# Rework of the background job generator that pre-builds output-projection operands (S parts and weight sums) during the second half's projection steps

A Trainium2 kernel in Tile, reviewed for correctness before it was run.

## The reference

~~~python
import math
import jax, jax.numpy as jnp
from jax import lax
import numpy as np
D_MODEL = 1024
BATCH = 1
SEQ = 2048
DEPTH = 1
EXPAND = 2
D_MIX = EXPAND * D_MODEL
D_CONV = D_MIX // 2
D_LRU = D_MIX - D_CONV
N_CONV_HEADS = 8
N_LRU_HEADS = 16
LRU_HEAD_DIM = D_LRU // N_LRU_HEADS
SHORT_CONV_WIDTH = 3
LRU_CONV_WIDTH = 4
RG_LRU_C = 8.0
RMS_EPS = 1e-6
IN_COLS = 4 * D_CONV + 2 * D_LRU
kernel_name = "hymba_shortconv_rglru_hybrid"
def rms_norm(x, g):
    xf = x.astype(jnp.float32)
    xf = xf * lax.rsqrt(jnp.mean(xf * xf, axis=-1, keepdims=True) + RMS_EPS)
    return xf.astype(x.dtype) * g
def headwise_rms_norm(y, n_heads, g):
    b, s, d = y.shape
    yh = y.reshape(b, s, n_heads, d // n_heads).astype(jnp.float32)
    yh = yh * lax.rsqrt(jnp.mean(yh * yh, axis=-1, keepdims=True) + RMS_EPS)
    return yh.reshape(b, s, d).astype(y.dtype) * g
def causal_depthwise_conv(u, w):
    k_width = w.shape[0]
    s = u.shape[1]
    up = jnp.pad(u, ((0, 0), (k_width - 1, 0), (0, 0)))
    out = up[:, 0:s, :] * w[0]
    for k in range(1, k_width):
        out = out + up[:, k:k + s, :] * w[k]
    return out
def short_conv_mixer(b_gate, c_gate, x_in, conv_w):
    return b_gate * causal_depthwise_conv(c_gate * x_in, conv_w)
def _lru_combine(left, right):
    a1, b1 = left
    a2, b2 = right
    return a1 * a2, a2 * b1 + b2
def rg_lru_mixer(x_in, conv_w, conv_b, w_a, b_a, w_i, b_i, lam):
    bsz, s, d = x_in.shape
    u = causal_depthwise_conv(x_in, conv_w) + conv_b
    uh = u.reshape(bsz, s, N_LRU_HEADS, LRU_HEAD_DIM)
    r = jax.nn.sigmoid(jnp.einsum('bshd,hde->bshe', uh, w_a).reshape(bsz, s, d) + b_a)
    i = jax.nn.sigmoid(jnp.einsum('bshd,hde->bshe', uh, w_i).reshape(bsz, s, d) + b_i)
    log_a = RG_LRU_C * r.astype(jnp.float32) * jax.nn.log_sigmoid(lam.astype(jnp.float32))
    a = jnp.exp(log_a)
    mult = jnp.sqrt(-jnp.expm1(2.0 * log_a))
    drive = mult * (i * u).astype(jnp.float32)
    _, h = lax.associative_scan(_lru_combine, (a, drive), axis=1)
    return h.astype(x_in.dtype)
def setup_inputs(seed: int = 0) -> dict:
    key = jax.random.key(seed)
    ks = jax.random.split(key, 16)
    f32 = jnp.float32
    x = jax.random.normal(ks[0], (BATCH, SEQ, D_MODEL), f32)
    ln_g = 1.0 + 0.02 * jax.random.normal(ks[1], (D_MODEL,), f32)
    w_in = jax.random.normal(ks[2], (D_MODEL, IN_COLS), f32) * D_MODEL ** -0.5
    conv_w = jax.random.normal(ks[3], (SHORT_CONV_WIDTH, D_CONV), f32) * SHORT_CONV_WIDTH ** -0.5
    lru_conv_w = jax.random.normal(ks[4], (LRU_CONV_WIDTH, D_LRU), f32) * LRU_CONV_WIDTH ** -0.5
    lru_conv_b = 0.02 * jax.random.normal(ks[5], (D_LRU,), f32)
    w_a = jax.random.normal(ks[6], (N_LRU_HEADS, LRU_HEAD_DIM, LRU_HEAD_DIM), f32) * LRU_HEAD_DIM ** -0.5
    b_a = 0.02 * jax.random.normal(ks[7], (D_LRU,), f32)
    w_i = jax.random.normal(ks[8], (N_LRU_HEADS, LRU_HEAD_DIM, LRU_HEAD_DIM), f32) * LRU_HEAD_DIM ** -0.5
    b_i = 0.02 * jax.random.normal(ks[9], (D_LRU,), f32)
    a_init = jax.random.uniform(ks[10], (D_LRU,), f32, minval=0.9, maxval=0.999)
    lam = jnp.log(a_init) - jnp.log1p(-a_init)
    conv_out_g = 1.0 + 0.02 * jax.random.normal(ks[11], (D_CONV,), f32)
    lru_out_g = 1.0 + 0.02 * jax.random.normal(ks[12], (D_LRU,), f32)
    w_out = jax.random.normal(ks[13], (D_MIX, D_MODEL), f32) * D_MIX ** -0.5
    final_g = 1.0 + 0.02 * jax.random.normal(ks[14], (D_MODEL,), f32)
    return {"x": x, "ln_g": ln_g, "w_in": w_in, "conv_w": conv_w,
            "lru_conv_w": lru_conv_w, "lru_conv_b": lru_conv_b,
            "w_a": w_a, "b_a": b_a, "w_i": w_i, "b_i": b_i, "lam": lam,
            "conv_out_g": conv_out_g, "lru_out_g": lru_out_g,
            "w_out": w_out, "final_g": final_g}
def reference(x, ln_g, w_in, conv_w, lru_conv_w, lru_conv_b, w_a, b_a, w_i, b_i,
              lam, conv_out_g, lru_out_g, w_out, final_g):
    h = x
    for _ in range(DEPTH):
        xn = rms_norm(h, ln_g)
        proj = jnp.einsum('bsd,de->bse', xn, w_in)
        splits = [D_CONV, 2 * D_CONV, 3 * D_CONV, 4 * D_CONV, 4 * D_CONV + D_LRU]
        b_gate, c_gate, x_conv, g_conv, x_lru, g_lru = jnp.split(proj, splits, axis=-1)
        y_conv = short_conv_mixer(b_gate, c_gate, x_conv, conv_w)
        y_conv = headwise_rms_norm(y_conv, N_CONV_HEADS, conv_out_g) * jax.nn.silu(g_conv)
        y_lru = rg_lru_mixer(x_lru, lru_conv_w, lru_conv_b, w_a, b_a, w_i, b_i, lam)
        y_lru = headwise_rms_norm(y_lru, N_LRU_HEADS, lru_out_g) * jax.nn.silu(g_lru)
        y = jnp.concatenate([y_conv, y_lru], axis=-1)
        h = h + jnp.einsum('bse,ed->bsd', y, w_out)
    return rms_norm(h, final_g)
_drawn_inputs = setup_inputs
def setup_inputs(seed=0):
    import zlib
    import numpy as np
    out = dict(_drawn_inputs(seed))
    spreads = {}
    factors = {'ln_g': 2.87,
     'b_a': 8.0,
     'b_i': 8.0,
     'conv_out_g': 32.34,
     'lru_out_g': 32.691,
     'final_g': 8.26,
     'lru_conv_b': 3.058}
    for name, (base, spread) in spreads.items():
        noise = np.random.default_rng([zlib.crc32(name.encode()), seed]).standard_normal(out[name].shape)
        drawn = base * np.exp(spread * noise) if base else spread * noise
        out[name] = __import__('jax').numpy.asarray(drawn.astype(out[name].dtype))
    for name, factor in factors.items():
        out[name] = (out[name] * factor).astype(out[name].dtype)
    return out
~~~

## The kernel before

This version deadlocked:

~~~text
DeadlockException: Deadlock detected!
Tile traw_9002 (needed by I-9003, InstDMACopy from kernel.py::354) is waiting for a slot of tag 'raw' of pool 'rawp' (bufs=8); all of that tag's slots are held by raw_8852, raw_8853, raw_8854, raw_8855, traw_8979, traw_8980, traw_8981, traw_8982.
Tile s_9151 (needed by I-9152, InstDMACopy from kernel.py::169) is waiting for a slot of tag 's' (without tag= or offset=, a tile's tag is its name) of pool 'sset' (bufs=7); all of that tag's slots are held by s_8725, s_8750, s_8785, s_8820, s_8868, s_8897, s_8935.
Tile xr_9208 (needed by I-9209, InstDMACopy from kernel.py::637) is waiting for a slot of tag 'ig' of pool 'work' (bufs=2); all of that tag's slots are held by xr_9058, xr_9060.
Tile fg_10289 (needed by I-10290, InstDMACopy from kernel.py::632) is waiting for a slot of tag 't' of pool 'work' (bufs=1); all of that tag's slots are held by t_8720.
If the tiles on a line above must be live at the same time, raise bufs= for their tag or give some of them another tag.
  line 1052, in kernel: with tile.TileContext(nc) as tc:
~~~

Parts that the change does not touch are left out, as marked.

~~~python
from contextlib import ExitStack
import numpy as np
import concourse.bass as bass
import concourse.bacc as bacc
import concourse.tile as tile
from concourse import mybir
from concourse.bass_utils import run_bass_kernel_spmd
from concourse.masks import make_identity
from concourse._compat import with_exitstack
F32 = mybir.dt.float32
F32R = mybir.dt.float32r
AF = mybir.ActivationFunctionType
ALU = mybir.AluOpType
P = 128
D = 1024
S = 2048
C = 512
NC = S // C
NB = C // P
KT = D // P
EPS = 1e-6
PE = mybir.EngineType.PE
R = 64
LN_G, CW, LW, LB, BA, BI, CG, LG = 0, 8, 32, 64, 72, 80, 88, 96
NPAR = 104
GB, GC, GX, GG, GLX, GLG = 0, 8, 16, 24, 32, 40
@with_exitstack
def hymba_kernel(ctx: ExitStack, tc: tile.TileContext, x, xt, w_in, par, lamc, w_gate, w_out, final_g, out):
    nc = tc.nc
    tp_ = ctx.enter_context(tc.tile_pool(name="tset", bufs=1))
    sp = ctx.enter_context(tc.tile_pool(name="sset", bufs=7))
    rawp = ctx.enter_context(tc.tile_pool(name="rawp", bufs=8))
    work = ctx.enter_context(tc.tile_pool(name="work", bufs=1))
    const = ctx.enter_context(tc.tile_pool(name="const", bufs=1))
    small = ctx.enter_context(tc.tile_pool(name="small", bufs=1))
    psu = ctx.enter_context(tc.tile_pool(name="psu", bufs=5, space=bass.MemoryType.PSUM))
    pss = ctx.enter_context(tc.tile_pool(name="pss", bufs=2, space=bass.MemoryType.PSUM))
    psn = ctx.enter_context(tc.tile_pool(name="psn", bufs=1, space=bass.MemoryType.PSUM))
    dram = ctx.enter_context(tc.tile_pool(name="dram", bufs=1, space=bass.MemoryType.DRAM))
    yd = [dram.tile([NB, P, 2 * KT, P], F32, name=f"yd{c}") for c in range(NC)]
    rsd = [dram.tile([NB, 3 * KT, P], F32, name=f"rsd{c}") for c in range(NC)]
    rsx = [dram.tile([NB, P], F32, name=f"rsx{c}") for c in range(2)]
    xnd = [dram.tile([KT, P, C], F32, name=f"xnd{c}") for c in range(2)]
    sd = [dram.tile([7, P, 2, C], F32, name=f"sd{n}") for n in range(3 * KT)]
    so = {(ph, m): dram.tile([7, P, 2, C], F32, name=f"so{ph}{m}") for ph in range(2) for m in range(NB)}
    td = {(t, j): dram.tile([4, P, C], F32, name=f"td{t}{j}") for t in (2, 3) for j in range(NB)}
    od = [dram.tile([P, D], F32, name=f"od{b}") for b in range(S // P)]
    def wt(tag, name, n=2 * C, dt=F32, bufs=1):
        return work.tile([P, n], dt, tag=tag, bufs=bufs, name=name)
    IG, O2, HL = 2, 2, 4
    def piece(name):
        return rawp.tile([P, C], F32, tag="raw", name=name)
    def aux(name):
        return small.tile([P, C], F32, tag="aux", bufs=4, name=name)
# ... lines 55 to 57 left out
    for b in range(NB):
        nc.sync.dma_start(x0[b], x[b * P:(b + 1) * P, :])
    pt = const.tile([P, NPAR], F32, name="pt")
    nc.scalar.dma_start(pt, par)
    ident = const.tile([P, P], F32, name="ident")
    make_identity(nc, ident)
    eps = const.tile([P, 1], F32, name="eps")
    nc.vector.memset(eps, EPS)
    warm = const.tile([P, 1], F32, name="warm")
    nc.scalar.activation(out=warm, in_=eps, func=AF.Exp)
    lam = const.tile([P, KT], F32, name="lam")
    nc.scalar.dma_start(lam, lamc)
    sel = const.tile([P, 3 * R], F32R, name="sel")
# ... lines 71 to 74 left out
    inv_hd = const.tile([R, 1], F32, name="inv_hd")
# ... lines 76 to 78 left out
    hx = const.tile([P, KT, 4], F32, name="hx")
    hp = const.tile([P, KT, 2], F32, name="hp")
    hl = const.tile([P, KT], F32, name="hl")
    klam = const.tile([P, KT], F32, name="klam")
    nklam = const.tile([P, KT], F32, name="nklam")
    def make_klam():
        w = [small.tile([P, KT], F32, tag=f"kl{j}", name="kl") for j in range(4)]
# ... lines 86 to 115 left out
    def tick():
# ... lines 117 to 120 left out
        for item in now:
            for f in item[1]:
                f()
        if work_on[0] is not None and next(work_on[0], 0) == 0:
            work_on[0] = None
    def tt(out, a, b, op, eng=None):
        (eng or nc.vector).tensor_tensor(out=out, in0=a, in1=b, op=op)
    def low(v, hl, eng=None):
        tt(hl[1], v, hl[0].bitcast(F32), ALU.subtract, eng)
    def s_tile(dst, i):
        t = sp.tile([P, 2, C], F32R, tag="s", name="s")
        dst[i] = (t[:, 0, :], t[:, 1, :])
        return t
    def s_plan(n, r, dst):
        a11, a12, a21, a22 = r
        t, tiles = {}, {}
        def add(i):
# ... lines 138 to 140 left out
            elif i == 1:
                t[1] = aux("s2")
                tt(t[1], t[2], a11, ALU.subtract)
            elif i == 3:
                tt(a21, a11, a21, ALU.subtract)
            else:
                tt(t[1], a12, t[1], ALU.subtract)
        def val(i):
            return {0: a11, 1: t.get(1), 2: t.get(2), 3: a21, 4: a12, 5: t.get(1), 6: a22}[i]
# ... lines 150 to 152 left out
        def lo(i, eng=None):
            low(val(i), dst[i], eng)
            if PLAIN <= n < 3 * KT:
                at(2 if eng else 1, lambda: nc.sync.dma_start(sd[n][i], tiles[i].bitcast(F32)))
        g = nc.gpsimd if n < 3 * KT else None
        return [lambda: (add(2), add(1)),
# ... lines 159 to 164 left out
                lambda: (hi(6), lo(6, g), lo(5))]
    def s_loads(src, dst):
        def one(i):
            tile_ = s_tile(dst, i)
            nc.sync.dma_start(tile_.bitcast(F32), src[i])
        return [lambda: None] + [lambda i=i: one(i) for i in ORDER]
    PLAIN = 3
    ORDER = (0, 1, 3, 2, 4, 5, 6)
    def t_tile(dst, i, j):
        hi = tp_.tile([P, C], F32R, tag=f"th{i}{j}", name="th")
        lo = tp_.tile([P, C], F32R, tag=f"tl{i}{j}", name="tl")
        return hi, lo
    class TPrep:
        def __init__(self, j, r, dst):
            self.j, self.r, self.dst, self.t = j, r, dst, {}
        def add(self, i):
            b11, b12, b21, b22 = (self.r.get(n) for n in range(4))
            t = self.t
            if i == 2:
                t[2] = aux("t1")
                tt(t[2], b12, b11, ALU.subtract)
            elif i == 1:
                t[1] = aux("t2")
                tt(t[1], b22, t[2], ALU.subtract)
            elif i == 3:
                tt(b12, b22, b12, ALU.subtract)
            else:
                tt(t[1], b21, t[1], ALU.subtract)
        def whole(self):
            b11, b12, b21, b22 = (self.r[n] for n in range(4))
            self.t = {1: b22, 2: b11, 6: b21}
            for i in (0, 5, 4):
                self.hi(i)
            self.lo(0)
            tt(b11, b12, b11, ALU.subtract)
            self.lo(5)
            tt(b12, b22, b12, ALU.subtract)
            self.hi(2)
            self.hi(3)
            tt(b22, b22, b11, ALU.subtract)
            self.hi(1)
            self.lo(4)
            self.lo(1)
            tt(b21, b21, b22, ALU.subtract)
            self.hi(6, b21)
            self.lo(3)
            self.lo(2)
            self.lo(6, None, b21)
        def val(self, i):
            b11, b12, b21, b22 = (self.r.get(n) for n in range(4))
            return {0: b11, 1: self.t.get(1), 2: self.t.get(2), 3: b12, 4: b21, 5: b22,
                    6: self.t.get(1)}[i]
        def hi(self, i, v=None):
            self.dst[i, self.j] = hl = t_tile(self.dst, i, self.j)
            nc.scalar.copy(hl[0], self.val(i) if v is None else v)
        def lo(self, i, eng=None, v=None):
            low(self.val(i) if v is None else v, self.dst[i, self.j], eng)
    steps = [(kind, 0, k) for k in range(KT) for kind in "lab"]
    steps += [(kind, 1, k) for k in (1, 0, *range(2, KT)) for kind in "lab"]
    steps += [("o", ph, m) for ph in range(2) for m in range(KT)]
    cols = {"l": (GLX, GLG), "a": (GC, GX), "b": (GB, GG)}
    def set_of(n):
        kind, h, _ = steps[n]
        return h + (2 if kind == "o" else 0)
    def opens(n):
        return n > 0 and set_of(n) != set_of(n - 1)
    def load_z(h, m, zr, wait):
        r = [piece("raw") for _ in range(4)]
        fs = []
        for i in range(2):
            c, b = divmod(2 * m + i, NB)
            assert c < 2 or normed
            zz_, zq_ = [], []
            z2 = wt(("u", "r")[i], "zr") if zr else None
            for q in range(2):
                zz = r[2 * i + q].rearrange("p (k t) -> p k t", k=NB)
                zq = z2[:, q * C:(q + 1) * C] if zr else piece("zr")
                k0 = (1 - h) * KT + q * NB
                nc.sync.dma_start(zz, yd[c][b, :, k0:k0 + NB, :])
                zq = zq.rearrange("p (k t) -> p k t", k=NB)
                if h == 1:
                    nc.sync.dma_start(zq, rsd[c][b:b + 1, k0:k0 + NB, :].broadcast_to((P, NB, P)))
                else:
                    nc.sync.dma_start(zq[:64], rsd[c][b:b + 1, k0:k0 + NB, :].broadcast_to((64, NB, P)))
                    k0 += KT
                    nc.sync.dma_start(zq[64:], rsd[c][b:b + 1, k0:k0 + NB, :].broadcast_to((64, NB, P)))
                fs.append(lambda zz=zz, zq=zq: tt(zz, zz, zq, ALU.mult))
        if wait is not None:
            for i in range(2):
                at(max(wait + i, 1), *fs[2 * i:2 * i + 2])
        return r, fs
    def load_s(n, d=2):
        kind, h, k = steps[n]
        if kind == "o":
            return load_z(h, k, True, d)[0]
        r = [piece("raw") for _ in range(4)]
        r[1], r[2] = r[2], r[1]
        for i in range(2):
            for q in range(2):
                nc.sync.dma_start(r[2 * i + q], w_in[cols[kind][i] + k, q])
        return r
    hlc = [0]
    def hl_tile(name, n=1):
        hlc[0] += n
        return [wt("hl", name, dt=F32R, bufs=HL) for _ in range(n)]
    def hl_done(n):
        hlc[0] -= n
    place = [0]
    made = set()
    CUR = [0]
    def may():
        p = place[0]
        if 8 <= p <= 12:
            return False
        return hlc[0] < (2 if p >= 20 or p <= 2 else 4)
    def w_blocks(t, j):
        k = j + (3 - t) * KT
        return [w_out[(k + i * NB) * P:(k + i * NB + 1) * P, q * C:(q + 1) * C]
                for i in range(2) for q in range(2)]
    def jobs():
        tjobs = [(t, j) for t in (2, 3) for j in range(NB)]
        for ph, m in ((0, 0), (0, 1), (1, 0), (1, 1), (0, 2), (0, 3), (1, 2), (1, 3)):
            if place[0] is None:
                return
            (a11, a12, a21, a22), fs = load_z(ph, m, False, None)
            yield
            yield
            for f in fs[:2]:
                f()
            yield
            for f in fs[2:]:
                f()
            yield
            x_ = aux("s3")
            tt(x_, a11, a21, ALU.subtract)
            tt(a21, a21, a22, ALU.add)
            tj = tjobs.pop(0)
            b = [piece("traw") for _ in range(4)]
            for n, src in enumerate(w_blocks(*tj)):
                nc.sync.dma_start(b[n], src)
            def sums():
                b11, b12, b21, b22 = b
                tt(b11, b12, b11, ALU.subtract)
                tt(b12, b22, b12, ALU.subtract)
            def more():
                b11, b12, b21, b22 = b
                tt(b22, b22, b11, ALU.subtract)
                tt(b21, b21, b22, ALU.subtract)
                for n, v in enumerate((b22, b11, b12, b21)):
                    nc.sync.dma_start(td[tj][n], v)
            prev = None
            nothing = lambda: None
            items = [(0, a11, lambda: tt(a11, a21, a11, ALU.subtract)), (3, x_, nothing), (2, a21, nothing),
                     (1, a11, nothing), (4, a12, lambda: tt(a12, a12, a11, ALU.subtract)),
                     (6, a22, nothing), (5, a12, nothing)]
            for n, (i, v, after) in enumerate(items):
                if prev:
                    prev()
                    prev = None
                if n == 2:
                    sums()
                if n == 3:
                    more()
                while not may():
                    yield
                t, = hl_tile("so")
                nc.scalar.copy(t[:, 0:C], v)
                def prev(t=t, i=i, v=v, after=after):
                    tt(t[:, C:2 * C], v, t[:, 0:C].bitcast(F32), ALU.subtract)
                    after()
                    at(1, lambda: nc.sync.dma_start(
                        so[ph, m][i], t.bitcast(F32).rearrange("p (h c) -> p h c", h=2)))
                    at(2, lambda: hl_done(1))
                yield
            prev()
            made.add((ph, m)); print("MADE", ph, m, CUR)
    class TParts:
        def __init__(self, t, dst):
            self.t, self.dst, self.r = t, dst, {}
            self.order = [(i, j) for i in ORDER for j in range(2)]
            self.order += [(i, j) for j in (2, 3) for i in ORDER]
            self.loaded = self.split = 0
        def load(self, n):
            for i, j in self.order[self.loaded:n]:
                w = w_blocks(self.t, j)
                src = {0: w[0], 4: w[2], 5: w[3]}.get(i)
                if src is None:
                    src = td[self.t, j][(1, 2, 3, 6).index(i)]
                self.r[i, j] = piece("traw")
                nc.sync.dma_start(self.r[i, j], src)
            self.loaded = max(n, self.loaded)
        def parts(self, n):
            todo = self.order[self.split:n]
            for q in range(0, len(todo), 2):
                for i, j in todo[q:q + 2]:
                    self.dst[i, j] = t_tile(self.dst, i, j)
                    nc.scalar.copy(self.dst[i, j][0], self.r[i, j])
                for i, j in todo[q:q + 2]:
                    low(self.r[i, j], self.dst[i, j])
                self.split += len(todo[q:q + 2])
                self.load(min(28, self.split + 6))
    def load_t(j, r, only=range(4)):
        for n in only:
            i, q = ((0, 0), (0, 1), (1, 1), (1, 0))[n]
            kt = j + i * NB
            r[2 * i + q] = piece("traw")
            nc.sync.dma_start(r[2 * i + q], xnd[q][kt])
    def rstd(rs, ss):
        nc.scalar.activation(out=rs, in_=ss, func=AF.Sqrt, scale=1.0 / D, bias=eps)
        nc.vector.reciprocal(out=rs, in_=rs)
    def norm_rows(b):
        junk = sp.tile([P, D], F32, tag="s", name="junk")
        ss = small.tile([P, 1], F32, tag="ss", bufs=4, name="ss")
        rs = small.tile([P, 1], F32, tag="rs", bufs=4, name="rs")
        nc.scalar.activation(out=junk, in_=x0[b], func=AF.Square, accum_out=ss)
        rstd(rs, ss)
        nc.vector.tensor_scalar(out=x0[b], in0=x0[b], scalar1=rs, scalar2=0.0,
                                op0=ALU.mult, op1=ALU.add)
    def turn(c, kt, dst, act):
        pool, tag = ((pss, "s"), (psu, "u"))[act]
        tp = pool.tile([P, C], F32, tag=tag, name="tp")
        for b in range(NB):
            nc.tensor.transpose(tp[:, b * P:(b + 1) * P], x0[c * NB + b][:, kt * P:(kt + 1) * P], ident)
        g = pt[:, LN_G + kt:LN_G + kt + 1]
        if act:
            nc.scalar.activation(out=dst, in_=tp, func=AF.Copy, scale=g)
        else:
            nc.vector.tensor_scalar(out=dst, in0=tp, scalar1=g, scalar2=None, op0=ALU.mult)
    def second_half():
        rs = [small.tile([P, NB], F32, tag="rs4", bufs=2, name="rs4") for _ in range(2)]
        def rows(c, b, ss):
            t = wt("hl", "xrow", bufs=HL)
            r0 = ((2 + c) * NB + b) * P
            nc.sync.dma_start(t, x[r0:r0 + P, :])
            at(3, lambda: nc.scalar.activation(out=t, in_=t, func=AF.Square, accum_out=ss[:, b:b + 1]))
        def root(c, ss):
            nc.scalar.activation(out=rs[c], in_=ss, func=AF.Sqrt, scale=1.0 / D, bias=eps)
            at(1, lambda: nc.vector.reciprocal(out=rs[c], in_=rs[c]))
            at(2, lambda: nc.sync.dma_start(rsx[c].rearrange("b p -> p b"), rs[c]))
        def cols(c, kt):
            t2 = wt("hl", "xcol", bufs=HL)
            rb, t = t2[:, 0:C], t2[:, C:2 * C]
            nc.sync.dma_start(rb.rearrange("p (b q) -> p b q", b=NB),
                              rsx[c].rearrange("(o b) p -> o b p", o=1).broadcast_to((P, NB, P)))
            nc.sync.dma_start(t, xt[kt * P:(kt + 1) * P, (2 + c) * C:(3 + c) * C])
            at(3, lambda: nc.vector.scalar_tensor_tensor(
                out=t, in0=t, scalar=pt[:, LN_G + kt:LN_G + kt + 1], in1=rb,
                op0=ALU.mult, op1=ALU.mult))
            at(4, lambda: nc.sync.dma_start(xnd[c][kt], t))
        free = [21 * k + s + 2 for k in range(KT) for s in (2, 15, 17, 20) if 21 * k + s > 20]
        ss = [small.tile([P, NB], F32, tag="ss4", bufs=2, name="ss4") for _ in range(2)]
        for c in range(2):
            for b in range(NB):
                at(free.pop(0) - 7, lambda c=c, b=b: rows(c, b, ss[c]))
            at(free[0] - 6, lambda c=c: root(c, ss[c]))
        for c in range(2):
            for kt in range(KT):
                at(free.pop(1) - 7, lambda c=c, kt=kt: cols(c, kt))
    norm_ps = [None, 0]
    normed = []
    def head_norms(h):
        rs = aux("hn")[:R]
        nc.scalar.activation(out=rs, in_=norm_ps[0], func=AF.Sqrt, scale=inv_hd, bias=eps[:R])
        at(1, lambda: nc.vector.reciprocal(out=rs, in_=rs))
        def store():
            for i in range(2):
                nc.sync.dma_start(rsd[2 * h + i].rearrange("b h t -> h b t"),
                                  rs[32 * i:32 * i + 3 * KT, :].rearrange("h (b t) -> h b t", b=NB))
            normed.extend([h] * h)
        at(3, store)
    def head_sums(h, qh, ql, col, row):
        if norm_ps[1] == 0:
            norm_ps[0] = psn.tile([P, C], F32, tag="norm", name="norm_ps")[:R]
# ... lines 438 to 446 left out
    def finish(d0, h, kt, y, sil, gain, col, row):
# ... lines 448 to 451 left out
        def store():
            for i in range(2):
                nc.sync.dma_start(yd[2 * h + i][:, :, kt, :].rearrange("b p t -> p b t"),
                                  sil[:, i * C:(i + 1) * C].rearrange("p (b t) -> p b t", b=NB))
        def f2():
# ... lines 457 to 459 left out
        def f3():
            v["ql"], = hl_tile("ql")
            tt(v["ql"], y, v["qh"].bitcast(F32), ALU.subtract)
        at(d0, f1)
        at(d0 + 1, store)
# ... lines 465 to 475 left out
    def load_gate_w(k):
        bd = aux("bd")[:, 0:2 * P].rearrange("p (h m) -> p h m", h=2)
        bh = small.tile([P, 2, P], F32R, tag="bh", name="bh")
        bl = small.tile([P, 2, P], F32R, tag="bl", name="bl")
        nc.sync.dma_start(bd, w_gate[k])
        def part():
            nc.gpsimd.tensor_scalar(out=bh, in0=bd, scalar1=1.0, scalar2=0.0, op0=ALU.mult, op1=ALU.add)
            nc.gpsimd.tensor_tensor(out=bl, in0=bd, in1=bh.bitcast(F32), op=ALU.subtract)
        at(3, part)
        return bh, bl
    LO, HI = slice(0, 64), slice(64, P)
    N2 = 2 * C
    def lru(h, k, late=0):
# ... lines 489 to 506 left out
        def sth():
            v["st"] = st = hl_tile("st", 2)
            at(6, lambda: hl_done(2))
            for j, hi in enumerate((LO, HI)):
                nc.scalar.copy(st[j][hi], v["u"][hi])
        def stl():
            st = v["st"]
            for j, (hi, lo) in enumerate(((LO, HI), (HI, LO))):
                tt(st[j][lo], v["u"][hi], st[j][hi].bitcast(F32), ALU.subtract)
        def gates(i):
            sl = slice(i * C, (i + 1) * C)
# ... lines 518 to 520 left out
            for j in range(2):
                ps.append(pss.tile([P, C], F32, tag="s", name="gate"))
# ... lines 523 to 525 left out
        def sigs(i):
            sl = slice(i * C, (i + 1) * C)
            for j, (hi, lo) in enumerate(((LO, HI), (HI, LO))):
                for g_, src, bias in ((v["r"], hi, BA), (v["i"], lo, BI)):
                    nc.scalar.activation(out=g_[hi, sl], in_=v["ps"][j][src], func=AF.Sigmoid,
                                         bias=pt[src, bias + k:bias + k + 1])
        def s0():
            tt(v["u"], v["i"], v["u"], ALU.mult)
# ... lines 534 to 569 left out
    def combine(dst, bank, other):
        if other is None:
            nc.scalar.copy(dst, bank)
        else:
# ... lines 574 to 605 left out
    def conv_b(h, k):
        g = wt("o2", "gb", bufs=O2)
        def put(which, bank, other):
            t = tcur["t"]
            if which == 11 and other is None:
                tt(t[:, 0:C], bank, t[:, 0:C], ALU.mult)
            elif which == 11:
                tt(other, bank, other, ALU.add)
                tt(t[:, 0:C], other, t[:, 0:C], ALU.mult)
            elif which == 12 and other is None:
                tt(t[:, C:N2], bank, t[:, C:N2], ALU.mult)
            elif which == 12:
# ... lines 618 to 626 left out
    def outp(ph, m):
        ob = [wt("o2", "ob", bufs=O2) for _ in range(2)]
        xr = {}
        if ph == 1 and m == 0:
            fg[0] = wt("t", "fg")
            nc.sync.dma_start(fg[0], final_g.rearrange("(o d) -> o d", o=1).broadcast_to((P, D)))
        def load():
            for i in range(2):
                tb = 2 * m + i
                xr[i] = wt("ig", "xr", bufs=IG)
                nc.sync.dma_start(xr[i], x[tb * P:(tb + 1) * P, :] if ph == 0 else od[tb])
        at(6 if m == 0 else 3, load)
        last = ph == 1 and m == KT - 1
        def fin(i):
            tb = 2 * m + i
            if ph == 0:
                at(1, lambda: tt(xr[i], xr[i], ob[i], ALU.add))
                at(2, lambda: nc.sync.dma_start(od[tb], xr[i]))
                return
            ss = small.tile([P, 2], F32, tag="ss", bufs=4, name="ss")
            rs = small.tile([P, 1], F32, tag="rs", bufs=4, name="rs")
# ... lines 648 to 650 left out
            def f2():
                nc.vector.reciprocal(out=rs, in_=rs)
                nc.vector.scalar_tensor_tensor(out=ob[i], in0=ob[i], scalar=rs, in1=fg[0],
                                               op0=ALU.mult, op1=ALU.mult)
                nc.sync.dma_start(out[tb * P:(tb + 1) * P, :], ob[i])
            if last and i == 1:
                for d in (1, 0):
# ... lines 658 to 662 left out
                for d in range(2):
                    ds_ = slice(d * C, (d + 1) * C)
                    nc.vector.scalar_tensor_tensor(out=ob[i][:, ds_], in0=ob[i][:, ds_], scalar=rs,
                                                   in1=fg[0][:, ds_], op0=ALU.mult, op1=ALU.mult)
                    (nc.sync, nc.scalar)[d].dma_start(out[tb * P:(tb + 1) * P, ds_], ob[i][:, ds_])
                return
            if last:
# ... lines 670 to 690 left out
        return put
    def mm(bank, S_, T_, i, j, start, stop, more=False, k=None):
        sh, sl = S_[i]
        th, tl = T_[i if k is None else k, j]
        js = slice(j * P, (j + 1) * P)
        for n, (a, b) in enumerate(((sh, th), (sh, tl), (sl, th))):
            nc.tensor.matmul(bank, a[:, js], b, start=start and n == 0, stop=stop and n == 2,
                             skip_group_check=more)
    def bank(s=False):
        if s:
            return pss.tile([P, C], F32, tag="s", name="bank")
        return psu.tile([P, C], F32, tag="u", name="bank")
    def sm(tag):
        return small.tile([P, C], F32, tag=tag, name=tag)
    N = len(steps)
    T = {}
# ... lines 707 to 709 left out
    def load_next(n, d=2):
        if n < N:
            Sn[n] = {}
            kind, h, k = steps[n]
            src = None
            if kind == "o":
                src = so[h, k] if (h, k) in made else None
            elif h == 1 and k > 0:
                src = sd[3 * k + "lab".index(kind)]
            plan[n] = s_loads(src, Sn[n]) if src is not None else s_plan(n, load_s(n, d), Sn[n])
    def prep(n, s):
        if n < N:
            plan[n][s]()
    ENG = mybir.EngineType
    g = nc.gpsimd
    with tc.manual_schedule(engines={ENG.PE, ENG.Activation, ENG.DVE, ENG.Pool}):
        make_klam()
        Wr = [load_s(0)]
        for b in range(NB, 2 * NB):
            nc.sync.dma_start(x0[b], x[b * P:(b + 1) * P, :])
        Wr.append(load_s(1))
        for b in range(NB):
            norm_rows(b)
        Sp = [{} for _ in range(PLAIN)]
        def s_hi(m, i, cast=None):
            s_tile(Sp[m], i)
            if cast is None:
                nc.scalar.copy(Sp[m][i][0], Wr[m][i])
            else:
# ... lines 739 to 742 left out
        Tp = [TPrep(j, tr[j], T) for j in range(NB)]
        raw0 = [wt("hl", "traw", bufs=HL) for _ in range(NB)]
        def first(j):
            for i in range(2):
# ... lines 747 to 772 left out
        def second(j):
            for n, tag in ((1, "tl6"), (3, "th6")):
                tr[j][n] = tp_.tile([P, C], F32, tag=f"{tag}{j}", name="traw")
# ... lines 776 to 791 left out
                put(11, c11, None)
                put(21, c21, None)
            for cc, aa in ((c12, 0), (c22, 2)):
                mm(cc, Sp[0], T, aa, j, j == 0, False, k=3)
                mm(cc, Sp[0], T, aa + 1, j, False, j == NB - 1, k=5)
        Wr.append(load_s(2))
        put(22, c22, None)
        put(12, c12, None)
        s_hi(1, 3)
        s_lo(1, 3)
        second_half()
        bits = []
        def bit(j):
            b11, b12, b21, b22 = (tr[j][n] for n in range(4))
            def split(i, v, eng=None):
                T[i, j] = t_tile(T, i, j)
                nc.scalar.copy(T[i, j][0], v)
                low(v, T[i, j], eng)
            return [lambda: tt(b11, b12, b11, ALU.subtract),
                    lambda: (tt(b12, b22, b12, ALU.subtract), split(2, b11, g)),
                    lambda: tt(b22, b22, b11, ALU.subtract),
                    lambda: (split(1, b22), last(j))]
        t6 = {}
        def last(j):
            t6[j] = aux("t6") if j == 3 else sm(("q1", "u2", "rr")[j])
            tt(t6[j], tr[j][2], tr[j][3], ALU.subtract)
        for j in range(NB):
            bits += bit(j)
        def do_bits(n):
            for f in bits[:n]:
                f()
            del bits[:n]
        def plain(m, order, after):
            cc = {}
            for s, which in enumerate(order):
                cc[which] = bank()
                aa, (ku, kl) = (0, 2)[which // 10 - 1], ((0, 4), (3, 5))[which % 10 - 1]
                for part in range(2):
                    tick()
                    after(2 * s + part)
                    for j in range(NB):
                        mm(cc[which], Sp[m], T, aa + part, j, part == 0 and j == 0,
                           part == 1 and j == NB - 1, k=(ku, kl)[part])
                yield which, cc[which]
        def after1(s):
            do_bits(2)
            if s in (2, 3):
                s_hi(2, s)
                s_lo(2, s, g)
            if s == 5:
                s_hi(2, 0)
                s_lo(2, 0)
            if s == 7:
                s_hi(2, 1)
                s_lo(2, 1)
        put = conv_a(0, 0)
        kept = {}
        for which, b in plain(1, (11, 12, 22, 21), after1):
            if which == 12:
                kept[12] = b
            else:
                put(which, b, None)
            if which == 22:
                put(12, kept[12], None)
        load_next(3)
        def after2(s):
            do_bits(2)
            if s in (1, 2, 3, 4, 6, 7):
                prep(3, (0, 1, 2, 3, 0, 4, 5)[s - 1])
            if s >= 4:
                j = s - 4
                T[3, j] = t_tile(T, 3, j)
                nc.scalar.copy(T[3, j][0], tr[j][1])
                low(tr[j][1], T[3, j])
                T[6, j] = t_tile(T, 6, j)
                nc.scalar.copy(T[6, j][0], t6[j])
                low(t6[j], T[6, j])
        put = conv_b(0, 0)
        for which, b in plain(2, (22, 12, 11, 21), after2):
            put(which, b, None)
        load_next(4)
        pend = Tq = None
        for n in range(PLAIN, N):
            kind, h, k = steps[n]
            S_ = Sn[n]
            jm = set_of(n) != set_of(n - 1)
            last = n + 1 == N
            new = not last and set_of(n + 1) != set_of(n)
            soon = n + 2 < N and set_of(n + 2) != set_of(n + 1)
            put = consumer[kind](h, k)
            CUR[:] = [n]
            if n == 10 * KT // 2 - 10:
                work_on[0] = jobs()
            if jm:
                bk = {}
                for j in range(NB):
                    place[0] = 2 * j
                    tick()
                    if j < 3:
                        tick()
                    if j == 0:
                        prep(n, 7)
                    if Tq is not None and j < 3:
                        Tq.parts((14, 21, 28)[j])
                    elif j == 0:
                        Tp[0].hi(6)
                        Tp[0].lo(6)
                        load_t(2, Tp[2].r)
                    elif j == 1:
                        load_t(3, Tp[3].r)
                    if Tq is None and j < 3:
                        Tp[j + 1].whole()
                    if j == 2:
                        load_next(n + 1, 0)
                    if j == 3:
                        prep(n + 1, 0)
                    for i in ORDER[:6]:
                        if j == 0:
                            bk[i] = bank(s=i == 2)
                        mm(bk[i], S_, T, i, j, j == 0, j == NB - 1)
                q1, u2, rr = sm("q1"), sm("u2"), sm("rr")
                nc.scalar.copy(q1, bk[0])
                prep(n + 1, 1)
                prep(n + 1, 2)
                tt(u2, bk[1], q1, ALU.add)
                prep(n + 1, 3)
                tt(rr, bk[2], u2, ALU.add)
                tt(u2, bk[3], u2, ALU.add)
                prep(n + 1, 4)
                put(11, bk[4], q1)
                put(22, bk[3], rr)
                put(12, bk[5], rr)
                prep(n + 1, 5)
                load_next(n + 2, 1)
                pend = (S_, None, put, u2)
                continue
            bk = {}
            for s in range(8 if new or last else 7):
                i = ((0, 6) + ORDER[1:])[s]
                place[0] = {"l": 0, "a": 7, "b": 14}.get(kind, 0) + s
                tick()
                if not opens(n):
                    if s == 0:
                        prep(n, 6)
                    elif s == 2:
                        prep(n, 7)
                if s > 0:
                    prep(n + 1, s - 1)
                if s == 3 and not new:
                    load_next(n + 2)
                nx = set_of(n + 2 if soon else n + 1) if soon or new else 0
                if soon and s == 3:
                    T2 = {}
                if nx == 1:
                    if soon and s == 4:
                        Tp = [TPrep(q, {}, T2) for q in range(NB)]
                        load_t(0, Tp[0].r)
                    if new:
                        if s == 1:
                            Tp[0].hi(0)
                            Tp[0].lo(0)
                        elif s == 2:
                            for q in (2, 1, 3):
                                Tp[0].add(q)
                        elif s == 3:
                            load_t(1, Tp[1].r)
                            Tp[0].hi(1)
                        elif s == 4:
                            Tp[0].hi(3)
                            Tp[0].lo(1)
                        elif s == 5:
                            Tp[0].hi(2)
                            Tp[0].lo(3)
                            Tp[0].add(6)
                        elif s == 6:
                            Tp[0].hi(4)
                            Tp[0].lo(4)
                            Tp[0].lo(2)
                        elif s == 7:
                            Tp[0].hi(5)
                            Tp[0].lo(5)
                elif nx:
# ... lines 974 to 978 left out
                if s == 1:
                    if pend is not None:
                        S6, B, put0, u20 = pend
                        alone = B is None
                        if alone:
                            B = bank()
# ... lines 985 to 1011 left out
            if new:
                T = T2
# ... lines 1014 to 1017 left out
_OUT_SHAPE = (1, S, D)
# ... lines 1019 to 1021 left out
def kernel(**inputs):
# ... lines 1023 to 1045 left out
    for name, v in host.items():
        v = np.ascontiguousarray(v)
        arrays[f"in_{name}_dram"] = v
        args.append(nc.dram_tensor(f"in_{name}_dram", v.shape, mybir.dt.from_np(v.dtype),
                                   kind="ExternalInput").ap())
    args.append(nc.dram_tensor("out_0_dram", (S, D), F32, kind="ExternalOutput").ap())
# ... lines 1052 to 1056 left out
~~~

## The change

While steps 30 to 47 run, a generator advanced by `tick()` prepares split operands for the output projection in DRAM (`so`) and the weight combinations `td`, so that the output steps can load them. The earlier version still had a job open when `TParts` began loading, and the two exhausted the eight `raw` slots. The list is cut from eight to six jobs. Each of the first four jobs now handles two weight blocks, so all eight `td` tiles are still produced in time. Debug prints and an unused early exit are removed.

~~~diff
--- before.py
+++ after.py
@@ -270,9 +270,8 @@
     def hl_done(n):
         hlc[0] -= n
     place = [0]
     made = set()
-    CUR = [0]
     def may():
         p = place[0]
         if 8 <= p <= 12:
             return False
@@ -282,11 +281,9 @@
         return [w_out[(k + i * NB) * P:(k + i * NB + 1) * P, q * C:(q + 1) * C]
                 for i in range(2) for q in range(2)]
     def jobs():
         tjobs = [(t, j) for t in (2, 3) for j in range(NB)]
-        for ph, m in ((0, 0), (0, 1), (1, 0), (1, 1), (0, 2), (0, 3), (1, 2), (1, 3)):
-            if place[0] is None:
-                return
+        for ph, m in ((0, 0), (0, 1), (1, 0), (1, 1), (0, 2), (0, 3)):
             (a11, a12, a21, a22), fs = load_z(ph, m, False, None)
             yield
             yield
             for f in fs[:2]:
@@ -297,22 +294,29 @@
             yield
             x_ = aux("s3")
             tt(x_, a11, a21, ALU.subtract)
             tt(a21, a21, a22, ALU.add)
-            tj = tjobs.pop(0)
-            b = [piece("traw") for _ in range(4)]
-            for n, src in enumerate(w_blocks(*tj)):
-                nc.sync.dma_start(b[n], src)
+            b = {}
+            def blocks():
+                if tjobs:
+                    b[0] = tjobs.pop(0)
+                    b[1] = [piece("traw") for _ in range(4)]
+                    for p, src in zip(b[1], w_blocks(*b[0])):
+                        nc.sync.dma_start(p, src)
             def sums():
-                b11, b12, b21, b22 = b
-                tt(b11, b12, b11, ALU.subtract)
-                tt(b12, b22, b12, ALU.subtract)
+                if b:
+                    b11, b12, b21, b22 = b[1]
+                    tt(b11, b12, b11, ALU.subtract)
+                    tt(b12, b22, b12, ALU.subtract)
             def more():
-                b11, b12, b21, b22 = b
-                tt(b22, b22, b11, ALU.subtract)
-                tt(b21, b21, b22, ALU.subtract)
-                for n, v in enumerate((b22, b11, b12, b21)):
-                    nc.sync.dma_start(td[tj][n], v)
+                if b:
+                    b11, b12, b21, b22 = b[1]
+                    tt(b22, b22, b11, ALU.subtract)
+                    tt(b21, b21, b22, ALU.subtract)
+                    for n, v in enumerate((b22, b11, b12, b21)):
+                        nc.sync.dma_start(td[b[0]][n], v)
+                    b.clear()
+            blocks()
             prev = None
             nothing = lambda: None
             items = [(0, a11, lambda: tt(a11, a21, a11, ALU.subtract)), (3, x_, nothing), (2, a21, nothing),
                      (1, a11, nothing), (4, a12, lambda: tt(a12, a12, a11, ALU.subtract)),
@@ -320,12 +324,14 @@
             for n, (i, v, after) in enumerate(items):
                 if prev:
                     prev()
                     prev = None
-                if n == 2:
+                if n in (2, 5):
                     sums()
+                if n in (3, 6):
+                    more()
                 if n == 3:
-                    more()
+                    blocks()
                 while not may():
                     yield
                 t, = hl_tile("so")
                 nc.scalar.copy(t[:, 0:C], v)
@@ -336,9 +342,9 @@
                         so[ph, m][i], t.bitcast(F32).rearrange("p (h c) -> p h c", h=2)))
                     at(2, lambda: hl_done(1))
                 yield
             prev()
-            made.add((ph, m)); print("MADE", ph, m, CUR)
+            made.add((ph, m))
     class TParts:
         def __init__(self, t, dst):
             self.t, self.dst, self.r = t, dst, {}
             self.order = [(i, j) for i in ORDER for j in range(2)]
@@ -878,10 +884,9 @@
             last = n + 1 == N
             new = not last and set_of(n + 1) != set_of(n)
             soon = n + 2 < N and set_of(n + 2) != set_of(n + 1)
             put = consumer[kind](h, k)
-            CUR[:] = [n]
-            if n == 10 * KT // 2 - 10:
+            if n == 3 * KT + 6:
                 work_on[0] = jobs()
             if jm:
                 bk = {}
                 for j in range(NB):
~~~

## The check

The check is the build for the chip, then a run in the instruction-level simulator with its race detector on. The run must end, and the outputs must be finite and agree with the reference within bounds. The ways it can end:

A. it passes
B. a data race: two accesses to the same memory (SBUF, PSUM or DRAM) that nothing orders, a PSUM bank conflict among them
C. a semaphore race: a wait that different increments can meet, or an increment or clear that is not ordered with a wait and can change what the wait sees
D. deadlock or hang: instructions wait on each other for ever, whether the build finds the cycle, the simulator stops, or the run times out
E. NaN or inf turns up in an output or on the way
F. wrong values: finite, but they differ from the reference by more than the check allows
G. a read of memory that was never written or still holds another tile's data, or an access out of bounds
H. the build refuses the kernel: no space, an operand or instruction that the hardware rules do not allow, or a check of the builder such as low-precision accumulation
I. the chip stops the program with an error

## The review, before the run

**Start and pace.** `n == 3 * KT + 6` is 30, the same as `10 * KT // 2 - 10`. `blocks()`, `sums()` and `more()` contain no yield, so the pace of the jobs is unchanged.

The old deadlock shows a job holding `raw_8852..8855` (from `load_z`) and `traw_8979..8982` (its weight blocks). `TParts.load` in the opening output step was waiting. The seven `s` tiles held date that job's start to about step 47, s = 6, the 126th tick. Seven jobs at about 18 ticks each end there, so the blocker was most likely job eight. The new list drops it.

**`raw` slots, 8.**
- `load_z(..., False, None)` takes 4 `raw` and 4 `zr`. The `zr` pieces are free after the `fs` multiplies, and the first `blocks()` takes 4.
- At `n == 3`, `more()` stores the old four and `blocks()` asks for four more. These wait for the `td` stores and for the last use of `a21`, which rest on DVE work already issued. No cycle.
- Steps 30 to 47 take S from `sd`, so no `load_s` competes. Jobs five and six hold no weight pieces.
- Around step 54, `TParts` shares with four pieces of step 55. Pieces are consumed in load order, so this appears safe, though some of that code is not shown.

**`td` coverage.** Four jobs with two blocks each make 8, with t = 2 finished by job two and t = 3 by job four. The order `(b22, b11, b12, b21)` matches `(1, 2, 3, 6).index(i)`, and the sums match `TPrep.whole`. `more()` uses `td[b[0]]` before `b.clear()`. Safe.

**hl tiles.** `may()` and the `hl_done` delays are unchanged. Safe.

**`so` stores: the least trusted place.** The store is deferred: `at(1, lambda: nc.sync.dma_start(so[ph, m][i], ...))`. `prev` binds `t`, `i`, `v` and `after` as defaults, but `ph` and `m` are free variables of the generator, read when the lambda runs.

For the first six items the generator is still inside the same job at the next tick, so the address is right. The seventh item `(5, a12, nothing)` differs:

1. After its yield, the generator calls the final `prev()`, which queues the store for the next tick.
2. In the same `next()` it runs `made.add((ph, m))`, rebinds `ph, m` to the next pair, calls `load_z` and only then yields.
3. The next `tick()` runs queued items before the generator, as shown by `for item in now` preceding `next(work_on[0], 0)`. The lambda therefore sees the new pair.

The consequences by job:
- Job (0,0) stores part 5 into `so[0,1][5]`.
- Job (0,1) stores into `so[1,0][5]`, (1,0) into `so[1,1][5]`, (1,1) into `so[0,2][5]`, and (0,2) into `so[0,3][5]`.
- Job (0,3) is last, keeps its own indices and overwrites that slot correctly.
- `so[0,0][5]` is never written by anyone.

Step 48 is `("o", 0, 0)`. `(0, 0)` is in `made`, so `load_next` chooses `s_loads(so[0, 0], ...)`, and `plan[6]` loads index 5. Tile can only order accesses that exist, so nothing stops this load. The simulator holds NaN in unwritten DRAM.

`mm(bk[5], S_, T, 5, ...)` then puts NaN in a bank, and `put(12, bk[5], rr)` carries it into `ob`, then `od` and the final row norm. The first 128 output rows are spoiled. Even with benign memory, (0,1), (1,0), (1,1) and (0,2) would use another block's part 5 and give wrong values.

This fault predates the edit, but the deadlock kept it from running.

**Races.** Tile tracks all DRAM and SBUF tiles here, and the double write to `so[0,3][5]` is ordered. The PSUM code is unchanged.

The remaining doubt is whether the run reports NaN or an unwritten read, and whether the build deadlocks first on a slot in code that is not shown.

A 4%, B 1%, C 1%, D 14%, E 44%, F 7%, G 27%, H 1%, I 1%

Forecast: E

## The result

The version produced NaN or inf.

~~~text
NonfiniteError: so00_120 has 131072 nan elements, 100%
~~~

## The repair

A later version passed the same check. Against the failing version:

~~~diff
--- before.py
+++ after.py
@@ -329,23 +329,23 @@
                     sums()
                 if n in (3, 6):
                     more()
                 if n == 3:
                     blocks()
                 while not may():
                     yield
                 t, = hl_tile("so")
                 nc.scalar.copy(t[:, 0:C], v)
-                def prev(t=t, i=i, v=v, after=after):
+                def prev(t=t, i=i, v=v, after=after, dst=so[ph, m]):
                     tt(t[:, C:2 * C], v, t[:, 0:C].bitcast(F32), ALU.subtract)
                     after()
                     at(1, lambda: nc.sync.dma_start(
-                        so[ph, m][i], t.bitcast(F32).rearrange("p (h c) -> p h c", h=2)))
+                        dst[i], t.bitcast(F32).rearrange("p (h c) -> p h c", h=2)))
                     at(2, lambda: hl_done(1))
                 yield
             prev()
             made.add((ph, m))
     class TParts:
         def __init__(self, t, dst):
             self.t, self.dst, self.r = t, dst, {}
             self.order = [(i, j) for i in ORDER for j in range(2)]
             self.order += [(i, j) for j in (2, 3) for i in ORDER]
~~~

## Which parts matter

Each of these was run through the same check:

- only the part of the repair at lines 338 to 338 (from `def prev(t=t, i=i, v=v, after=after):`) of the failing version: produced NaN or inf, as before

## Why

**The fault.** The store of each split part is queued for a later tick and looks up its destination only when it runs:

`at(1, lambda: nc.sync.dma_start(`
`so[ph, m][i], t.bitcast(F32).rearrange("p (h c) -> p h c", h=2)))`

`prev` freezes `t`, `i`, `v` and `after` as defaults. `ph` and `m` stay free variables of the generator `jobs()`, which rebinds them at each trip of its `for ph, m in ...` loop.

**Order of events.** For the first six items of a job, `prev()` is called while the next item is set up. The store is due one tick later, and `tick()` runs its queued items before `next(work_on[0], 0)`. The generator is then still in the same job, so the address is right.

The seventh item is `(5, a12, nothing)`. Its `prev()` runs after the item loop. In the same resumption the generator executes `made.add((ph, m))`, takes the next pair, calls `load_z` and only then yields. The queued store runs at the next tick and sees the next job's pair.

Job (0,0) therefore stores part 5 into `so[0, 1][5]`, and each later job but the last does likewise with its successor. The last job, (0,3), has no successor and stores correctly over what (0,2) left there. No job precedes (0,0), so nothing writes `so[0, 0][5]`.

`made` still contains (0,0), so `load_next` for step 48, `("o", 0, 0)`, chooses `s_loads(so[0, 0], ...)`. That loads all seven parts, including part 5.

**The message.** `so00_120 has 131072 nan elements, 100%` names that DRAM tile. One part of `[7, P, 2, C]` is 128 × 2 × 512 = 131072 elements, while the whole tile has 917504. The count is exactly one part, wholly unwritten. Memory never written is NaN in the simulator.

**The repair.** It adds `dst=so[ph, m]` to the defaults of `prev`, evaluated when `prev` is defined and the pair is still the current job's. It also changes the store to `dst[i]`. The lambda now closes over `prev`'s own `dst`.

The run of line 338 alone shows that the default by itself does not cure the fault. With the default added but the lambda still reading `so[ph, m]`, the result was NaN as before. The new default is simply unused. The change at the store is what moves the address, and it needs the default to supply `dst`; that line alone was not run.

Together they cure the fault, because every part goes to its own job's tile. The whole repair passed the check, values included. Silencing the NaN, for example by zeroing `so[0, 0]`, would leave (0,1), (1,0), (1,1) and (0,2) with another block's part 5; not run.

**What did not cause it.** The repair leaves the changed job list, `blocks()`, `sums()`, `more()` and the start step as they were. The late lookup is already in the version before, which never got past its slot deadlock.

**Not settled.** The message gives neither the part index nor the instruction; part 5 follows from the code. The body of `at` is left out, so "one tick later" is taken from its use. The wrong values in the other four blocks were never reached by a run. Which job held the slots in the old deadlock is also not shown.

## On a chip

Yes. By the code, the build fixes the store addresses, so a chip would also never write `so[0, 0][5]` and would feed whatever that DRAM held into the first output block, while four other blocks would use a neighbour's part 5. The result would be wrong output; nothing shown says the chip would report an error.

## The review in hindsight

The review was right in cause and letter. The deciding step was listing what `prev` binds as defaults, noticing that `ph` and `m` were not among them, and then following the seventh item through a single `next()`: final `prev()`, `made.add`, rebinding, `load_z`, yield. That separated the one bad part from the six good ones and singled out `so[0,0][5]` as the slot nobody writes. The size in the message, one part of seven, agrees.

Two points go beyond what the run shows. The review followed the NaN through `put(12, bk[5], rr)` into `ob` and the final norm, but the message names the DRAM tile itself, so the check stopped at the source. Its account of the old deadlock, with about 18 ticks per job and job eight as the blocker, rests on pacing that no run confirms; the forecast did not need it.

## What to carry to other kernels

When a generator queues a closure for later, list every free name in the closure and ask what each holds when it runs. Check the last item of each trip separately, because the generator may rebind its loop variables before the queue is served. Binding the value as a default helps only if the deferred body uses that name: here the default alone still gave NaN. When a change clears a build-time deadlock, review the older code too, since it may never have run.
